# A change to a kernel

A Trainium2 kernel in Tile. Each change is traced through the code before it is run; then its result is given, and at the end why.

## The inputs

From the reference program:

~~~python
D_MODEL = 1024
BATCH = 1
SEQ = 512
DEPTH = 2
N_MIXERS = 2
MIX_WIDTH = D_MODEL
X_WIDTH = D_MODEL // 4
N_X_HEADS = 4
X_HEAD_DIM = X_WIDTH // N_X_HEADS
SEQ_MIX_WIDTH = MIX_WIDTH - X_WIDTH
LIN_HEAD_DIM = 128
N_LIN_HEADS = SEQ_MIX_WIDTH // LIN_HEAD_DIM
CONV_WIDTH = 4
CHUNK = 64
SB_HEAD_DIM = 64
N_SB_HEADS = SEQ_MIX_WIDTH // SB_HEAD_DIM
SB_BLOCK = 128
N_MEM = 256
D_FF = 4 * D_MODEL
EPS = 1e-6
N_A_LAYERS = (DEPTH + 1) // 2
N_B_LAYERS = DEPTH // 2
IN_A = 4 * SEQ_MIX_WIDTH + 2 * N_LIN_HEADS + X_WIDTH
IN_B = 3 * SEQ_MIX_WIDTH + X_WIDTH
DEPTH_2 = 1
MEM_LEN = 256
POOL_WIDTH = D_MODEL // 2
POOL_WINDOWS = (2, 4, 8, 16)
POOL_GROUPS = len(POOL_WINDOWS)
POOL_GROUP_WIDTH = POOL_WIDTH // POOL_GROUPS
DIFF_HEADS = 4
DIFF_HEAD_DIM = 64
DIFF_V_DIM = 2 * DIFF_HEAD_DIM
Q_WIDTH = DIFF_HEADS * 2 * DIFF_HEAD_DIM
ATTN_WIDTH = DIFF_HEADS * DIFF_V_DIM
MIX_WIDTH_2 = POOL_WIDTH + ATTN_WIDTH
Q_BLOCK = 128
ROPE_THETA = 10000.0
CROSS_HEADS = 4
NORM_EPS = 1e-6
def setup_inputs(seed=0):
    out = dict(first_inputs(seed))
    for name, value in second_inputs(seed + 1).items():
        if name != "x":
            out[name + "_2"] = value
    return out
def setup_inputs(seed=0):
    import zlib
    import numpy as np
    out = dict(_drawn_inputs(seed))
    spreads = {}
    factors = {'mem_norm': 3.485,
     'dt_bias_a': 8.0,
     'g_mix_2': 8.0,
     'pool_scale_2': 8.0,
     'lambda_q1_2': 8.0,
     'lambda_k1_2': 8.0,
     'lambda_q2_2': 4.113,
     'lambda_k2_2': 8.0,
     'g_subln_2': 34.511,
     'g_cross_2': 8.0,
     'g_mem_2': 8.0,
     'g_mlp_2': 16.411,
     'g_final_2': 8.03}
    for name, (base, spread) in spreads.items():
        noise = np.random.default_rng([zlib.crc32(name.encode()), seed]).standard_normal(out[name].shape)
        drawn = base * np.exp(spread * noise) if base else spread * noise
        out[name] = jnp.asarray(drawn.astype(out[name].dtype))
    for name, factor in factors.items():
        out[name] = (out[name] * factor).astype(out[name].dtype)
    return out
~~~

## The kernel

This version passes the check below. Parts that the changes do not touch are left out, as marked.

~~~python
# ... lines 1 to 5 stand in the diff
import concourse.tile as tile
from concourse import bass_utils, mybir
F32 = mybir.dt.float32
F32R = mybir.dt.float32r
BF16 = mybir.dt.bfloat16
AF = mybir.ActivationFunctionType
ALU = mybir.AluOpType
AX = mybir.AxisListType
PSUM = bass.MemoryType.PSUM
T, D, FF, M, W, P = 512, 1024, 4096, 256, 768, 128
NT = T // P
EPS = 1e-6
LIN_H, SB_H, X_H, DIFF_H = 6, 12, 4, 4
# ... lines 19 to 21 left out
TB = 3
def ws(w):
    k, n = w.shape
# ... lines 25 to 27 left out
def xs(w, kt, n):
    k, nn = w.shape
    return np.ascontiguousarray(
        w.reshape(k // (kt * P), kt, P, nn // n, n).transpose(3, 0, 2, 1, 4)
    ).reshape(nn // n, k // (kt * P), P, kt * n)
def constants():
# ... lines 34 to 46 left out
    inv = (f(10000.0) ** (-np.arange(0, dh, 2, dtype=f) / f(dh))).astype(f)
# ... lines 48 to 56 left out
def arrange(a):
# ... lines 58 to 64 left out
    cols = [np.concatenate([w[:, 4 * W:4 * W + 2 * LIN_H], pad], 1)]
    cols += [w[:, j * W + h * P:j * W + (h + 1) * P] for h in range(LIN_H) for j in range(3)]
    cols += [w[:, 4 * W + 2 * LIN_H:], w[:, 3 * W:4 * W]]
    o["wia"] = ws(np.concatenate(cols, 1))
    o["conv"] = np.ascontiguousarray(
        f["conv_w_a"][0].reshape(4, 3, LIN_H, P).transpose(3, 2, 1, 0)).reshape(P, -1)
# ... lines 71 to 78 left out
    o["wibv"] = xs(w[:, 2 * W:3 * W], 4, 256)
    for i in range(2):
        o[f"wmk{i}"] = ws(f["w_mem_kv"][i][:, :256])
        o[f"wmv{i}"] = xs(f["w_mem_kv"][i][:, 256:], 4, 256)
        o[f"wo{i}"] = xs(f["w_out"][i], 2, 512)
        o[f"wu{i}"] = ws(f["w_up"][i])
        o[f"wd{i}"] = xs(f["w_down"][i], 2, 512)
        for n in ("pre_mix", "post_mix", "pre_mlp", "post_mlp"):
            o[f"g_{n}{i}"] = f[f"norm_{n}"][i].reshape(1, D)
    o["g_mem"] = f["mem_norm"].reshape(1, D)
    w = f["w_in_2"][0]
    o["wi2"] = ws(np.concatenate([w[:, :1536], w[:, 2048:]], 1))
    o["wi2v"] = xs(w[:, 1536:2048], 2, 512)
    o["wpool"] = np.ascontiguousarray(f["w_pool_2"][0].transpose(1, 0, 2)).reshape(P, 512)
    o["pscale"] = np.ascontiguousarray(f["pool_scale_2"][0].reshape(4, P).T)
    o["lam"] = np.concatenate([f[f"lambda_{n}_2"].reshape(-1) for n in ("q1", "k1", "q2", "k2")]).reshape(1, 256)
    o["gsub"] = f["g_subln_2"].reshape(P, 1)
    o["wo2"] = xs(f["w_out_2"][0], 2, 512)
    o["wcq"] = ws(f["w_cq_2"][0])
    o["wck"] = ws(f["w_ckv_2"][0][:, :D])
    o["wcv"] = xs(f["w_ckv_2"][0][:, D:], 2, 512)
    o["wco"] = xs(f["w_co_2"][0], 2, 512)
    o["wu2"] = ws(f["w_up_2"][0])
    o["wd2"] = xs(f["w_down_2"][0], 2, 512)
    for n, s in (("mix2", "g_mix_2"), ("cross2", "g_cross_2"), ("mem2", "g_mem_2"), ("mlp2", "g_mlp_2"),
                 ("final", "g_final_2")):
        o[f"g_{n}"] = f[s].reshape(1, D)
    return {k: np.ascontiguousarray(v) for k, v in o.items()}
class Net:
    def __init__(self, ctx, tc, I, out):
        self.tc, self.nc, self.I, self.out, self.ctx = tc, tc.nc, I, out, ctx
# ... lines 110 to 116 stand in the diff
        nc.gpsimd.memset(self.mhalf, -0.5)
        self.eps = self.filled(self.cp, [P, 1], EPS, "eps")
        self.kv_next = None
# ... lines 120 to 129 stand in the diff
        t = pool.tile(list(ap.shape), F32, name=name)
        self.nc.sync.dma_start(t, ap)
        if not r:
            return t
        q = pool.tile(list(ap.shape), F32R, name=name + "r")
        self.nc.scalar.activation(q, t, AF.Copy)
        return q
    def filled(self, pool, shape, value, name, dt=F32):
        t = pool.tile(shape, F32, name=name)
        self.nc.gpsimd.memset(t, value)
        if dt == F32:
            return t
# ... lines 142 to 149 stand in the diff
    def wchunk(self, ap, into=None):
        n = ap.shape[-1]
        s = self.wp.tile([P, D], F32, name="ws", tag="ws", bufs=3)
        self.nc.sync.dma_start(s[:, :n], ap)
        if into is None:
            h = self.wp.tile([P, D], F32R, name="wh", tag="wh", bufs=WB)
            l = self.wp.tile([P, D], F32R, name="wl", tag="wl", bufs=WB)
        else:
            h, l = into
        self.split(h[:, :n], l[:, :n], s[:, :n])
        return h, l
    def mm3(self, out, lhs, rhs, start, stop):
        mm = self.nc.tensor.matmul
        mm(out, lhs[0], rhs[0], start=start, stop=False)
        mm(out, lhs[0], rhs[1], start=False, stop=False)
        mm(out, lhs[1], rhs[0], start=False, stop=stop)
    def gain(self, np_, name):
        g = np_.tile([P, D], F32, name="g", tag="g", bufs=self.gb)
        self.nc.sync.dma_start(g, self.I[name].partition_broadcast(P))
        return g
    def half(self, np_):
        return np_.tile([P, 512], F32, name="wide", tag="wide", bufs=4)
    def square_sum(self, np_, src, acc):
        junk = np_.tile([P, 512], BF16, name="junk", tag="junk")
        self.nc.scalar.activation(junk, src, AF.Square, scale=1 / 32.0, accum_out=acc)
    def rstd(self, np_, ss):
        nc = self.nc
        v = np_.tile([P, 1], F32, name="v", tag="v", bufs=4)
# ... lines 178 to 180 left out
    def norm_t(self, np_, src, g, hi, lo, t):
        nc = self.nc
        ss = np_.tile([P, 2], F32, name="ss", tag="ss", bufs=8)
        for j in range(2):
            self.square_sum(np_, src[j], ss[:, j:j + 1])
        r = self.rstd(np_, ss)
        for j in range(2):
# ... lines 188 to 194 stand in the diff
            self.split(hi[j][:, :, c], lo[j][:, :, c], tp)
    def quad(self, pool, tag, bufs):
        a = [pool.tile([P, 4, T], F32R, name=tag, tag=tag, bufs=bufs) for _ in range(4)]
        return [a[0], a[2]], [a[1], a[3]]
    def htiles(self):
        return self.quad(self.hp, "h", 4)
    def xhalves(self, t):
        return [self.x[t][:, j * 512:(j + 1) * 512] for j in range(2)]
    def prenorm(self, np_, gname, tiles):
        g = self.gain(np_, gname)
        return lambda t: self.norm_t(np_, self.xhalves(t), g, tiles[0], tiles[1], t)
    def hblk(self, h, k, cols=slice(None)):
        return h[0][k // 4][:, k % 4, cols], h[1][k // 4][:, k % 4, cols]
    def project(self, wname, blocks, h, done, ahead=0, n=T):
        todo = list(blocks)
        groups = ([todo[:ahead]] if ahead else []) + [[b] for b in todo[ahead:]]
# ... lines 211 to 217 stand in the diff
                        c = slice(k * P, (k + 1) * P)
                        self.mm3(p[:, r], (w[0][:, c], w[1][:, c]), self.hblk(h, k, r), k == 0, k == 7)
            for b, p in zip(group, pp):
                done(b, p)
    def out_gemm(self, wd, lhs, n, kt, done, tiles=range(NT), lead=0, corder=None, tag="acc", into=None):
        order = list(corder or range(wd.shape[0]))
        wc = {c: self.wchunk(wd[c], into(j) if into else None) for j, c in enumerate(order)}
        acc = {t: self.bank(tag)[:, :n] for t in tiles} if lead else {}
        def go(t, c):
            for k in range(kt):
                s = slice(k * n, (k + 1) * n)
                self.mm3(acc[t], lhs(c * kt + k, t), (wc[c][0][:, s], wc[c][1][:, s]), c == order[0] and k == 0,
                         c == order[-1] and k == kt - 1)
        for c in order[:lead]:
            for t in tiles:
                go(t, c)
        for t in tiles:
            if not lead:
                acc[t] = self.bank(tag)[:, :n]
            for c in order[lead:]:
                go(t, c)
            done(t, acc[t])
    def add_normed(self, np_, t, yg, ss):
# ... lines 241 to 245 left out
    def mix_out(self, tp, wname, mixed, gname, corder, after, lead=3, store=True):
        nc = self.nc
        g = self.gain(tp, gname) if gname else None
        y, ss, big = {}, {}, {}
        def into(j):
            if j % 2 == 0:
                big[0] = [tp.tile([P, 4, T], F32R, name="big", tag="big", bufs=8) for _ in range(2)]
            return [b[:, (j % 2) * 2:(j % 2) * 2 + 2, :].rearrange("p a n -> p (a n)") for b in big[0]]
        for nh in range(2):
# ... lines 255 to 268 left out
            self.out_gemm(self.I[wname][nh], lambda k, t: self.hblk(mixed, k, slice(t * P, (t + 1) * P)), 512, 2, done,
                          lead=lead if nh == 0 else 0 if store else 1, corder=corder, into=into if nh and store else None)
    def split_mixed(self, mix, order=range(8)):
# ... lines 272 to 280 left out
            u = [[tp.tile([P, 4, T], F32R, name="big", tag="big", bufs=8) for _ in range(2)] for _ in range(2)]
# ... lines 282 to 325 left out
    def mem_kv(self, layer, mh, kdone, vdone):
        self.project(f"wmk{layer}", range(2), mh, kdone, n=M)
        self.out_gemm(self.I[f"wmv{layer}"][0], lambda kb, t: self.hblk(mh, kb, slice(t * P, (t + 1) * P)), 256, 4,
                      vdone, tiles=range(2), tag="ps")
# ... lines 330 to 348 left out
    def attend(self, pool, np_, scores, scale, tag):
        nc = self.nc
        pt = [pool.tile([P, 2, T], F32R, name="m4", tag="m4", bufs=self.m4) for _ in range(2)]
        ps = []
# ... lines 353 to 363 left out
    def mem_attention(self, pool, np_, q, k, v, mix):
        for h in range(X_H):
# ... lines 366 to 369 left out
            self.stacked_av(lambda: self.half(np_), [(v[j][:, h], *pt[j], 0) for j in range(2)], mix[6 + b], r, "ps")
    def stacked_av(self, scratch, terms, dst, r, tag):
        nc = self.nc
        o = self.bank(tag)
        n = len(terms)
        for j, (v, ph, pl, t0) in enumerate(terms):
            vv = v.rearrange("p a d -> p (a d)")
            nc.tensor.matmul(o[:, t0:], vv, ph, start=j == 0, stop=False)
            nc.tensor.matmul(o[:, t0:], vv, pl, start=False, stop=j == n - 1)
        tmp = scratch()
        nc.scalar.activation(tmp[r, :], o[64:128, :], AF.Copy)
        nc.vector.tensor_tensor(out=dst[r, :], in0=o[0:64, :], in1=tmp[r, :], op=ALU.add)
    def mem_q(self, pool):
        a = [pool.tile([P, 2, T], F32R, name="m4", tag="m4", bufs=self.m4) for _ in range(2)]
        return a, lambda b, p: self.split(a[0][:, b, :], a[1][:, b, :], p)
    def mix_tiles(self, kp):
        return {b: kp.tile([P, T], F32, name=f"mix{b}") for b in range(8)}
    def layer0(self, h, kp, fp, dp):
        mix = self.mix_tiles(kp)
        st = {}
        def first(b, p):
            if b == 0:
                st["ba"] = self.half(fp)
# ... lines 393 to 407 stand in the diff
        k1, v1 = (self.cp.tile([P, 2, M], F32, name=n) for n in ("mk1", "mv1"))
        self.kv_next = k1, v1
        self.mem_kv(1, mh, lambda b, p: self.nc.scalar.activation(k1[:, b, :], p, AF.Copy),
                    lambda t, p: self.nc.scalar.activation(v1[:, t, :], p, AF.Copy))
        q, qd = self.mem_q(fp)
# ... lines 413 to 419 stand in the diff
        self.project("wia", range(21, 27), h, gate)
        return self.split_mixed(mix, (6, 7, 0, 1, 2, 3, 4, 5))
    def sigmoid(self, t, y):
# ... lines 423 to 426 left out
    def delta_setup(self, dp, ba):
        nc = self.nc
        self.tri = self.const("tri", dp)
        self.levels = self.const("levels", dp)
        self.onorm = self.const("onorm", dp)
        self.ones = self.filled(dp, [P, P], 1.0, "ones")
        self.lnq = self.filled(dp, [P, 1], -0.5 * math.log(128.0), "lnq")
        al = dp.tile([P, LIN_H], F32, name="al")
        nc.sync.dma_start(al, self.I["alog"].partition_broadcast(P))
        db = dp.tile([P, LIN_H], F32, name="db")
        nc.sync.dma_start(db, self.I["dtb"].partition_broadcast(P))
        nc.scalar.activation(al, al, AF.Exp)
        tp = self.bank("acc", (P, NT, P))
        for c in range(NT):
            nc.tensor.transpose(tp[:, c, :], ba[:, c * P:(c + 1) * P], self.ident)
        sh = [P, NT, LIN_H]
# ... lines 443 to 445 left out
        nc.scalar.activation(beta, tp[:, :, 0:LIN_H], AF.Exp, scale=-1.0)
# ... lines 447 to 449 left out
        nc.vector.tensor_tensor(out=a, in0=tp[:, :, LIN_H:2 * LIN_H], in1=bc(db), op=ALU.add)
# ... lines 451 to 455 left out
        nc.vector.scalar_tensor_tensor(out=g, in0=a, scalar=-1.0, in1=bc(al), op0=ALU.mult, op1=ALU.mult)
        cs = self.bank("acc")
# ... lines 458 to 464 left out
        nc.vector.tensor_tensor(out=f(ekd), in0=cs[:, 32:56], in1=f(gc), op=ALU.subtract)
        nc.scalar.activation(f(ekd), f(ekd), AF.Exp)
        self.d = dict(beta=beta, g=g, gc=gc, egc=egc, ekd=ekd, elast=elast)
# ... lines 468 to 474 stand in the diff
            nc.scalar.activation(t, t, AF.Exp, scale=-0.5)
        else:
            nc.scalar.activation(t, t, AF.Exp, scale=-0.5, bias=bias)
    def delta_head(self, dp, hd):
        nc = self.nc
        if hd == 0:
            self.conv = self.const("conv", dp)
        y = {}
        def take(b, p):
            j = (b - 1) % 3
            o = dp.tile([P, T], F32, name=f"in{j}", tag=f"in{j}", bufs=3 if j == 0 else 2)
            y[j] = o
            w = self.conv[:, (hd * 3 + j) * 4:(hd * 3 + j) * 4 + 4]
            nc.scalar.activation(o, p, AF.Copy, scale=w[:, 3:4])
# ... lines 489 to 500 stand in the diff
        big = lambda n, bufs=1: dp.tile(s3, F32, name=n, tag=n, bufs=bufs)
        col = lambda n: d[n][:, :, hd].unsqueeze(2).broadcast_to(s3)
        t4 = range(NT)
        tmp = lambda: dp.tile([P, T], F32, name="t", tag="t", bufs=TB)
        for s, b in ((k, None), (q, self.lnq)):
            rn = tmp()
            self.inv_norm(rn, s, 1.0, b)
            nc.vector.tensor_tensor(out=s, in0=s, in1=rn, op=ALU.mult)
        q, k = v3(q), v3(k)
        gb = self.bank("acc", s3)
        for c in t4:
            mm(gb[:, c, :], d["g"][:, c, hd:hd + 1].broadcast_to([P, P]), self.tri, start=True, stop=True)
        du = big("du")
# ... lines 514 to 516 left out
        nc.gpsimd.affine_select(out=du, in_=du, pattern=[[0, NT], [1, P]], compare_op=ALU.is_ge, fill=0.0, base=0,
                                channel_multiplier=-1)
        eg = v3(tmp())
        nc.scalar.activation(eg, gb, AF.Exp)
        G, Q = self.bank("acc", s3), self.bank("acc", s3)
        for c in t4:
            mm(G[:, c, :], k[:, c, :], k[:, c, :], start=True, stop=True)
        for c in t4:
            mm(Q[:, c, :], k[:, c, :], q[:, c, :], start=True, stop=True)
        intra = big("intra", 2)
        nc.vector.tensor_tensor(out=intra, in0=Q, in1=du, op=ALU.mult)
        nc.vector.tensor_tensor(out=du, in0=du, in1=col("beta"), op=ALU.mult)
        nt = big("nt", 2)
        nc.vector.tensor_tensor(out=nt, in0=G, in1=du, op=ALU.mult)
        nc.vector.tensor_tensor(out=q, in0=eg, in1=q, op=ALU.mult)
        kt, vt = self.bank("acc", s3), self.bank("acc", s3)
        for c in t4:
            nc.tensor.transpose(kt[:, c, :], k[:, c, :], self.ident)
        for c in t4:
            nc.tensor.transpose(vt[:, c, :], v3(v)[:, c, :], self.ident)
        ke, kd, vs = big("ke", 2), big("kd", 2), big("vs", 2)
# ... lines 538 to 543 stand in the diff
            cm = big("cm", 4)
# ... lines 545 to 574 stand in the diff
        for c in t4:
            mm(vp[:, c, :], U[:, c, :], vs[:, c, :], start=True, stop=S is None)
            if S is not None:
                mm(vp[:, c, :], nw[:, c, :], S, start=False, stop=True)
            vn = dp.tile([P, P], F32, name="vn", tag="vn", bufs=2)
            nc.scalar.activation(vn, vp[:, c, :], AF.Copy, scale=d["beta"][:, c, hd:hd + 1])
            if S is not None:
                mm(op[:, c, :], S, q[:, c, :], start=True, stop=False)
            mm(op[:, c, :], vn, intra[:, c, :], start=S is None, stop=True)
            if c < NT - 1:
                sp = self.bank("acc")[:, :P]
                mm(sp, kd[:, c, :], vn, start=True, stop=True)
                S2 = dp.tile([P, P], F32, name="S", tag="S", bufs=2)
                if S is None:
                    nc.vector.tensor_copy(S2, sp)
                else:
                    nc.vector.scalar_tensor_tensor(out=S2, in0=S, scalar=d["elast"][:, c, hd:hd + 1], in1=sp,
# ... lines 592 to 598 stand in the diff
        nc = self.nc
        mix = self.mix_tiles(kp)
        ntri = self.const("ntri", hp, True)
        nones = self.filled(hp, [P, P], -1.0, "nones", F32R)
        pairs = [[] for _ in range(6)]
        def take(b, p):
            a = hp.tile([P, T], F32R, name="qkh", tag="qkh", bufs=4)
            l = hp.tile([P, T], F32R, name="qkl", tag="qkl", bufs=4)
# ... lines 607 to 610 left out
            else:
                self.split(a, l, p)
            pairs[b // 2].append((a, l))
        v = {}
        def values(g):
            def done(t, p):
                v[t, g] = hp.tile([P, 4, 2, 64], F32R, name="sv", tag="sv", bufs=8)
                self.split(v[t, g][:, :, 0, :], v[t, g][:, :, 1, :], p.rearrange("p (h d) -> p h d", h=4))
            self.out_gemm(self.I["wibv"][g], lambda k, t: self.hblk(h, k, slice(t * P, (t + 1) * P)), 256, 4, done,
                          tag="ps")
        self.project("wib", range(4), h, take, 4)
        values(0)
        for b in range(6):
# ... lines 624 to 627 left out
            for j in range(2):
                hd = 2 * b + j
                self.sb_head(hp, hd, *pairs[b], [v[t, hd // 4][:, hd % 4] for t in range(NT)], mix[b], ntri, nones)
        k, vv, kd, vd = self.mem_kv_tiles(fp)
        k1, v1 = self.kv_next or (None, None)
        if k1 is None:
            mh = self.mem_norm(fp, fp, "mem", "g_mem")
            self.mem_kv(1, mh, kd, vd)
        else:
            for j in range(2):
                kd(j, k1[:, j, :])
                vd(j, v1[:, j, :])
        q, qd = self.mem_q(fp)
        self.project("wib", (12, 13), h, lambda b, p: qd(b - 12, p))
        self.mem_attention(fp, fp, q, k, vv, mix)
        return self.split_mixed(mix)
    def sb_head(self, hp, hd, k, q, v, dst, ntri, nones):
        nc = self.nc
        mm = nc.tensor.matmul
        r = slice((hd % 2) * 64, (hd % 2) * 64 + 64)
        place = {0: (0, 0), 1: (1, 0), 3: (1, 384), 2: (2, 0)}
        used = [512, 512, 256]
        n = lambda j: T - j * P
# ... lines 651 to 659 stand in the diff
            self.split(H[:, :used[i]], L[:, :used[i]], t)
            return H, L
# ... lines 662 to 668 stand in the diff
                    self.mm3(zb[i][:, o:o + n(j)], (k[0][r, kc], k[1][r, kc]), (q[0][r, qc], q[1][r, qc]), True, True)
            u = used[i]
            z = hp.tile(sh, F32, name="zs", tag="zs", bufs=4)[:, :u]
            t = hp.tile(sh, F32, name="t", tag="t", bufs=TB)[:, :u]
            nc.vector.tensor_copy(z, zb[i][:, :u])
            nc.scalar.activation(t, z, AF.Abs)
# ... lines 675 to 688 stand in the diff
                tail = tb[:, o:o + n(j)]
                mm(tail, ntri, lh[j], start=True, stop=False)
                mm(tail, ntri, ll[j], start=False, stop=j == 3)
                for b in range(j + 1, 4):
                    o2 = (b - j) * P
                    mm(tail[:, o2:], nones, lh[b], start=False, stop=False)
                    mm(tail[:, o2:], nones, ll[b], start=False, stop=b == 3)
# ... lines 696 to 707 stand in the diff
    def mixer2(self, h, kp, bp):
        nc = self.nc
        mix = self.mix_tiles(kp)
        self.ones = self.filled(bp, [P, P], 1.0, "ones")
        qk, v = {}, {}
        cos, sin, swap = self.const("cos", bp), self.const("sin", bp), self.const("swap", bp, True)
        tmp = lambda: bp.tile([P, T], F32, name="w", tag="w", bufs=8)
        def rope(b, p):
# ... lines 716 to 722 stand in the diff
            nc.vector.tensor_tensor(out=t1, in0=p, in1=cos, op=ALU.mult)
            nc.vector.tensor_tensor(out=t2, in0=sw, in1=sin, op=ALU.mult)
            nc.vector.tensor_tensor(out=t1, in0=t1, in1=t2, op=ALU.add)
            a = bp.tile([P, T], F32R, name="qh", tag="qh", bufs=4)
            l = bp.tile([P, T], F32R, name="ql", tag="ql", bufs=4)
            self.split(a, l, t1)
            qk[b] = (a, l)
        self.project("wi2", [4, 8, 5, 9], h, rope, 4)
        self.diff_setup(bp)
        def vdone(t, p):
# ... lines 733 to 739 stand in the diff
            self.diff_head(bp, hd, qk[4 + hd], qk[8 + hd], v, mix[4 + hd], tmp)
        self.pool_setup(bp)
        self.project("wi2", range(4), h, lambda b, p: self.pool_group(bp, b, p, mix[b], tmp))
        def gate(b, p):
            t = tmp()
            self.sigmoid(t, p)
            nc.vector.tensor_tensor(out=mix[b - 12], in0=mix[b - 12], in1=t, op=ALU.mult)
        self.project("wi2", range(12, 20), h, gate)
        return self.split_mixed(mix)
    def diff_setup(self, bp):
        nc = self.nc
        lm = bp.tile([P, 256], F32, name="lm")
        nc.sync.dma_start(lm, self.I["lam"].partition_broadcast(P))
        pr = bp.tile([P, 2, 64], F32, name="lpr")
        l4 = lm.rearrange("p (a b d) -> p a b d", a=2, b=2)
        nc.vector.tensor_tensor(out=pr, in0=l4[:, :, 0, :], in1=l4[:, :, 1, :], op=ALU.mult)
        s = bp.tile([P, 2], F32, name="ls")
        nc.vector.tensor_reduce(out=s, in_=pr, axis=AX.X, op=ALU.add)
        nc.scalar.activation(s, s, AF.Exp)
        self.lam = bp.tile([P, 1], F32, name="lamv")
        nc.vector.tensor_tensor(out=self.lam, in0=s[:, 0:1], in1=s[:, 1:2], op=ALU.subtract)
        nc.vector.tensor_scalar(self.lam, self.lam, LAM_INIT, None, op0=ALU.add)
        self.causal_r = self.const("causal", bp, True)
        self.ident_r = bp.tile([P, P], F32R, name="ident_r")
        nc.scalar.activation(self.ident_r, self.ident, AF.Copy)
        self.gsub = self.const("gsub", bp)
        self.gsub8 = bp.tile([P, 1], F32, name="gsub8")
# ... lines 767 to 782 stand in the diff
                nc.vector.tensor_reduce(out=m, in_=s, axis=AX.X, op=ALU.max)
                nc.vector.tensor_scalar(m, m, -0.125, None, op0=ALU.mult)
                p = tmp()[:, :n]
                z = bp.tile([P, 1], F32, name="dz", tag="dz", bufs=8)
                nc.scalar.activation(p, s, AF.Exp, bias=m, scale=0.125, accum_out=z)
                nc.vector.reciprocal(z, z)
                ps.append(p)
                zs.append(z)
            nc.vector.tensor_tensor(out=zs[1], in0=zs[1], in1=self.lam, op=ALU.mult)
# ... lines 792 to 807 stand in the diff
    def pool_setup(self, bp):
        self.icnt = self.const("icnt", bp)
        self.pscale = self.const("pscale", bp)
        self.wpl = [bp.tile([P, 512], F32R, name=n) for n in ("wplh", "wpll")]
        self.wchunk(self.I["wpool"], self.wpl)
    def pool_group(self, bp, g, p, dst, tmp):
        nc = self.nc
        w = POOL_WINDOWS[g]
        u = tmp()
        nc.scalar.activation(u, p, AF.Copy)
        cur, sh = u, 1
        while sh < w:
            nx = tmp()
            nc.vector.tensor_copy(nx[:, :sh], cur[:, :sh])
            nc.vector.tensor_tensor(out=nx[:, sh:], in0=cur[:, sh:], in1=cur[:, :T - sh], op=ALU.add)
            cur, sh = nx, sh * 2
        z = tmp()
        nc.vector.scalar_tensor_tensor(out=z[:, 16:], in0=cur[:, 16:], scalar=1.0 / w, in1=u[:, 16:], op0=ALU.mult,
                                       op1=ALU.subtract)
        nc.vector.tensor_tensor(out=z[:, :16], in0=cur[:, :16], in1=self.icnt[:, g * 16:(g + 1) * 16], op=ALU.mult)
        nc.vector.tensor_tensor(out=z[:, :16], in0=z[:, :16], in1=u[:, :16], op=ALU.subtract)
# ... lines 829 to 835 stand in the diff
    def cross2(self, xp, mixed):
        self.m4 = 9
        mh = self.mem_norm(xp, xp, "mem2", "g_mem2")
        h = self.quad(xp, "hc", 4)
        self.mix_out(xp, "wo2", mixed, None, range(4), self.prenorm(xp, "g_cross2", h), store=False)
        q, v = {}, {}
        k = [xp.tile([P, 8, M], F32R, name=f"ck{j}") for j in range(2)]
        self.project("wck", range(8), mh, lambda b, p: self.split(k[0][:, b, :], k[1][:, b, :], p), n=M)
        for t in range(2):
            v[t] = [xp.tile([P, D], F32R, name="cv", tag="cv", bufs=4) for _ in range(2)]
        mixed = self.htiles()
        for hd in range(X_H):
            if hd % 2 == 0:
                def vdone(t, p):
                    c = slice(hd * 256, hd * 256 + 512)
                    self.split(v[t][0][:, c], v[t][1][:, c], p)
                self.out_gemm(self.I["wcv"][hd // 2], lambda kb, t: self.hblk(mh, kb, slice(t * P, (t + 1) * P)), 512,
                              2, vdone, tiles=range(2), tag="ps", lead=1)
            q, qd = self.mem_q(xp)
            self.project("wcq", (2 * hd, 2 * hd + 1), h, lambda b, p: qd(b % 2, p), 0 if hd else 2)
            def scores(s, c):
                for b in range(2):
                    kb = 2 * hd + b
                    self.mm3(s, (q[0][:, b, c], q[1][:, b, c]), (k[0][:, kb, :], k[1][:, kb, :]), b == 0, b == 1)
            pt = self.attend(xp, xp, scores, 1 / 16.0, "acc")
            for b in range(2):
                kb = 2 * hd + b
                o = self.bank("acc")
                for j in range(2):
                    e = slice(kb * P, (kb + 1) * P)
                    self.mm3(o, (v[j][0][:, e], v[j][1][:, e]), pt[j], j == 0, j == 1)
                self.split(*self.hblk(mixed, kb), o)
        return mixed
def build(tc, I, out, stages="012"):
    with ExitStack() as ctx:
        net = Net(ctx, tc, I, out)
        nc = net.nc
# ... lines 873 to 912 stand in the diff
            def final(t):
                ss = tp.tile([P, 2], F32, name="ss", tag="ss", bufs=8)
                for j in range(2):
                    net.square_sum(tp, net.xhalves(t)[j], ss[:, j:j + 1])
                r = net.rstd(tp, ss)
                for j in range(2):
                    c = slice(j * 512, (j + 1) * 512)
                    y = net.half(tp)
                    nc.vector.scalar_tensor_tensor(out=y, in0=net.x[t][:, c], scalar=r, in1=g[:, c], op0=ALU.mult,
                                                   op1=ALU.mult)
                    nc.sync.dma_start(out[t * P:(t + 1) * P, c], y)
            net.mlp(tp, 2, hm, None, final)
def kernel(**inputs):
    arrays = arrange(inputs)
    nc = bacc.Bacc("TRN2", target_bir_lowering=False, num_devices=1)
    aps = {k: nc.dram_tensor(k + "_dram", v.shape, F32, kind="ExternalInput").ap() for k, v in arrays.items()}
    out = nc.dram_tensor("out_0_dram", (T, D), F32, kind="ExternalOutput").ap()
# ... lines 930 to 932 left out
    return np.asarray(r.results[0]["out_0_dram"]).reshape(1, T, D)
~~~

## The check

Each version is built for the chip and then run in the instruction-level simulator with its race detector on. The run must end, and the outputs must be finite and agree with the reference within bounds. A version can fail by a data race, a semaphore race, a deadlock, NaN or inf, wrong values, a read of memory that it has not written, or a refusal by the build. The simulator fills memory that was never written with NaN and refuses most reads of bytes that still belong to an earlier tile. Tile gives a tile its slot at its first write; tiles of one tag take their slots in the order in which the code first writes them, while other ready work may be reordered; a deadlock over slots is found when the kernel is built.

## Change 1, to the kernel above

~~~diff
--- before.py
+++ after.py
@@ -1,5 +1,5 @@
 import math
-from contextlib import ExitStack
+from contextlib import ExitStack, contextmanager
 import numpy as np
 import concourse.bacc as bacc
 import concourse.bass as bass
@@ -110,7 +110,6 @@
         nc = self.nc
         pool = lambda n, **k: ctx.enter_context(tc.tile_pool(name=n, bufs=1, **k))
         self.cp, self.wp, self.hp = pool("const"), pool("weights"), pool("acts")
-        self.ps = pool("psum", space=PSUM)
         nc.scalar.preload_act_table_set("natural_log_exp_and_others")
         self.ident = self.const("ident")
         self.mhalf = self.cp.tile([P, 1], F32, name="mhalf")
@@ -120,10 +119,11 @@
         self.m4, self.gb = 4, 2
     def pool(self, name):
         return self.tc.tile_pool(name=name, bufs=1, reuse_waits="tile")
-    def load_x(self, pool):
+    def load_x(self, pool, src=None):
+        src = src or [self.I["x"][t * P:(t + 1) * P, :] for t in range(NT)]
         self.x = [pool.tile([P, D], F32, name=f"x{t}") for t in range(NT)]
         for t in range(NT):
-            self.nc.sync.dma_start(self.x[t], self.I["x"][t * P:(t + 1) * P, :])
+            self.nc.sync.dma_start(self.x[t], src[t])
     def const(self, name, pool=None, r=False):
         ap = self.I[name]
         pool = pool or self.cp
@@ -142,8 +142,14 @@
         q = pool.tile(shape, dt, name=name + "r")
         self.nc.vector.tensor_copy(q, t)
         return q
-    def bank(self, tag="ps", shape=(P, 512)):
-        return self.ps.tile(list(shape), F32, name=tag, tag=tag, bufs=3 if tag == "ps" else 5)
+    @contextmanager
+    def psum(self, name, alias=None, **banks):
+        with self.tc.tile_pool(name="psum_" + name, bufs=1, space=PSUM, reuse_waits="tile") as pool:
+            self.ps, self.banks, self.alias = pool, banks, alias or {}
+            yield
+    def bank(self, tag, shape=(P, 512)):
+        tag = self.alias.get(tag, tag)
+        return self.ps.tile(list(shape), F32, name=tag, tag=tag, bufs=self.banks[tag])
     def split(self, hi, lo, src):
         self.nc.scalar.activation(hi, src, AF.Copy)
         self.nc.vector.tensor_tensor(out=lo, in0=src, in1=hi.bitcast(F32), op=ALU.subtract)
@@ -188,7 +194,7 @@
             y = self.half(np_)
             nc.vector.scalar_tensor_tensor(out=y, in0=src[j], scalar=r, in1=g[:, j * 512:(j + 1) * 512], op0=ALU.mult,
                                            op1=ALU.mult)
-            tp = self.bank("ps", (P, 4, P))
+            tp = self.bank("tp", (P, 4, P))
             for k in range(4):
                 nc.tensor.transpose(tp[:, k, :], y[:, k * P:(k + 1) * P], self.ident)
             c = slice(t * P, (t + 1) * P)
@@ -211,7 +217,7 @@
         for i, group in enumerate(groups):
             split = ahead and i == 0
             wc = [self.wchunk(self.I[wname][b]) for b in group]
-            pp = [self.bank("ps" if j < 3 else "acc")[:, :n] for j in range(len(group))]
+            pp = [self.bank("ps")[:, :n] for _ in group]
             for r in ([slice(0, n // 2), slice(n // 2, n)] if split else [slice(0, n)]):
                 for w, p in zip(wc, pp):
                     for k in range(8):
@@ -393,15 +399,18 @@
                 self.nc.scalar.activation(st["ba"], p, AF.Copy)
             else:
                 done0(b, p)
-        chain = self.delta_head(dp, 0)
-        done0 = chain["take"]
+        heads = [self.delta_head(dp, hd) for hd in range(LIN_H)]
+        done0 = heads[0]["take"]
         self.project("wia", range(4), h, first, 4)
         self.delta_setup(dp, st["ba"])
-        for hd in range(LIN_H):
+        for hd in range(LIN_H + 1):
+            if 0 < hd < LIN_H:
+                self.project("wia", range(1 + 3 * hd, 4 + 3 * hd), h, heads[hd]["take"])
+            if hd < LIN_H:
+                self.delta_prepare(dp, hd, heads[hd])
             if hd:
-                chain = self.delta_head(dp, hd)
-                self.project("wia", range(1 + 3 * hd, 4 + 3 * hd), h, chain["take"])
-            chain["run"](mix[hd])
+                self.delta_inverse(dp, heads[hd - 1])
+                self.delta_scan(dp, hd - 1, heads[hd - 1], mix[hd - 1])
         mh = self.mem_norm(fp, fp, "mem", "g_mem")
         k, v, kd, vd = self.mem_kv_tiles(fp)
         self.mem_kv(0, mh, kd, vd)
@@ -413,7 +422,7 @@
         self.project("wia", (19, 20), h, lambda b, p: qd(b - 19, p))
         self.mem_attention(fp, fp, q, k, v, mix)
         def gate(b, p):
-            t = dp.tile([P, T], F32, name="t", tag="t", bufs=TB)
+            t = dp.tile([P, T], F32, name="ts", tag="ts", bufs=2)
             self.sigmoid(t, p)
             self.nc.vector.tensor_tensor(out=t, in0=p, in1=t, op=ALU.mult)
             self.nc.vector.tensor_tensor(out=mix[b - 21], in0=mix[b - 21], in1=t, op=ALU.mult)
@@ -468,7 +477,7 @@
     def inv_norm(self, t, src, scale, bias):
         nc = self.nc
         nc.scalar.activation(t, src, AF.Square)
-        s = self.bank("acc")
+        s = self.bank("o")
         nc.tensor.matmul(s, self.ones, t, start=True, stop=True)
         nc.scalar.activation(t, s, AF.Ln, scale=scale, bias=self.eps)
         if bias is None:
@@ -489,12 +498,14 @@
             for s in (1, 2, 3):
                 nc.vector.scalar_tensor_tensor(out=o[:, s:], in0=p[:, :T - s], scalar=w[:, 3 - s:4 - s],
                                                in1=o[:, s:], op0=ALU.mult, op1=ALU.add)
-            t = dp.tile([P, T], F32, name="t", tag="t", bufs=TB)
+            t = dp.tile([P, T], F32, name="ts", tag="ts", bufs=2)
             self.sigmoid(t, o)
             nc.vector.tensor_tensor(out=o, in0=o, in1=t, op=ALU.mult)
-        return dict(take=take, run=lambda dst: self.delta_run(dp, hd, y[0], y[1], y[2], dst))
-    def delta_run(self, dp, hd, q, k, v, dst):
+        y["take"] = take
+        return y
+    def delta_prepare(self, dp, hd, st):
         nc, d = self.nc, self.d
+        q, k, v = (st[j] for j in range(3))
         mm = nc.tensor.matmul
         s3 = [P, NT, P]
         v3 = lambda t: t.rearrange("p (c d) -> p c d", c=NT)
@@ -538,6 +549,10 @@
         nc.vector.tensor_tensor(out=ke, in0=kt, in1=col("egc"), op=ALU.mult)
         nc.vector.tensor_tensor(out=kd, in0=kt, in1=col("ekd"), op=ALU.mult)
         nc.scalar.activation(vs, vt, AF.Copy)
+        st.update(q=q, intra=intra, nt=nt, ke=ke, kd=kd, vs=vs)
+    def delta_inverse(self, dp, st):
+        nc, mm, s3, t4, nt = self.nc, self.nc.tensor.matmul, [P, NT, P], range(NT), st["nt"]
+        big = lambda n, bufs=1: dp.tile(s3, F32, name=n, tag=n, bufs=bufs)
         X, U = big("X", 2), big("U", 2)
         eye = self.ident.unsqueeze(1).broadcast_to(s3)
         for lev in range(7):
@@ -545,30 +560,34 @@
             mask = self.levels[:, lev * P:(lev + 1) * P].unsqueeze(1).broadcast_to(s3)
             nc.gpsimd.tensor_tensor(out=cm, in0=nt, in1=mask, op=ALU.mult)
             if lev == 0:
-                tp = self.bank("acc", s3)
+                tp = self.bank("inv", s3)
                 for c in t4:
                     nc.tensor.transpose(tp[:, c, :], cm[:, c, :], self.ident)
                 nc.vector.tensor_tensor(out=X, in0=eye, in1=tp, op=ALU.subtract)
                 nc.vector.tensor_tensor(out=U, in0=eye, in1=cm, op=ALU.subtract)
                 continue
-            ap = self.bank("acc", s3)
+            ap = self.bank("inv", s3)
             for c in t4:
                 mm(ap[:, c, :], cm[:, c, :], X[:, c, :], start=True, stop=True)
             A = big("A", 3)
             nc.scalar.activation(A, ap, AF.Copy)
-            zt = self.bank("acc", s3)
+            zt = self.bank("inv", s3)
             for c in t4:
                 mm(zt[:, c, :], A[:, c, :], U[:, c, :], start=True, stop=True)
             if lev < 6:
-                z = self.bank("acc", s3)
+                z = self.bank("inv", s3)
                 for c in t4:
                     mm(z[:, c, :], U[:, c, :], A[:, c, :], start=True, stop=True)
                 nc.vector.tensor_tensor(out=X, in0=X, in1=z, op=ALU.subtract)
             nc.vector.tensor_tensor(out=U, in0=U, in1=zt, op=ALU.subtract)
+        st["U"] = U
+    def delta_scan(self, dp, hd, st, dst):
+        nc, mm, s3, t4, d = self.nc, self.nc.tensor.matmul, [P, NT, P], range(NT), self.d
+        q, intra, ke, kd, vs, U = (st[n] for n in ("q", "intra", "ke", "kd", "vs", "U"))
         wp = self.bank("acc", s3)
         for c in t4:
             mm(wp[:, c, :], ke[:, c, :], U[:, c, :], start=True, stop=True)
-        nw = big("nw")
+        nw = dp.tile(s3, F32, name="nw", tag="nw")
         nc.scalar.activation(nw, wp, AF.Copy, scale=-1.0)
         vp, op = self.bank("acc", s3), self.bank("acc", s3)
         S = None
@@ -592,7 +611,7 @@
                                                    op0=ALU.mult, op1=ALU.add)
                 S = S2
         of = op.rearrange("p c d -> p (c d)")
-        rn = tmp()
+        rn = dp.tile([P, T], F32, name="t", tag="t", bufs=TB)
         self.inv_norm(rn, of, 1 / 128.0, None)
         nc.vector.scalar_tensor_tensor(out=dst, in0=of, scalar=self.onorm, in1=rn, op0=ALU.mult, op1=ALU.mult)
     def layer1(self, h, kp, fp, hp):
@@ -651,9 +670,9 @@
         sh = [P, T]
         def views(banks):
             return {j: banks[i][:, o:o + n(j)] for j, (i, o) in place.items()}
-        def masked_split(i, t):
-            H = hp.tile(sh, F32R, name="sh", tag="sh", bufs=5)
-            L = hp.tile(sh, F32R, name="sl", tag="sl", bufs=5)
+        def masked_split(i, t, use, bufs):
+            H = hp.tile(sh, F32R, name=use + "h", tag=use + "h", bufs=bufs)
+            L = hp.tile(sh, F32R, name=use + "l", tag=use + "l", bufs=bufs)
             for j, (bi, o) in place.items():
                 if bi == i:
                     self.strictly_before(t[:, o:o + P])
@@ -662,7 +681,7 @@
         zs, lh, ll = [], [], []
         zb = {}
         for i in range(3):
-            zb[i] = self.bank("acc")
+            zb[i] = self.bank("z")
             for j, (bi, o) in place.items():
                 if bi == i:
                     kc, qc = slice(j * P, (j + 1) * P), slice(j * P, T)
@@ -675,14 +694,14 @@
             nc.scalar.activation(t, t, AF.Exp, scale=-1.0)
             nc.scalar.activation(t, t, AF.Ln, bias=1.0)
             nc.vector.scalar_tensor_tensor(out=t, in0=z, scalar=0.0, in1=t, op0=ALU.max, op1=ALU.add)
-            H, L = masked_split(i, t)
+            H, L = masked_split(i, t, "l", 4)
             zs.append(z)
             lh.append(H)
             ll.append(L)
         lh, ll = views(lh), views(ll)
         ah, al = [], []
         for i in range(3):
-            tb = self.bank("acc")
+            tb = self.bank("tail")
             for j, (bi, o) in place.items():
                 if bi != i:
                     continue
@@ -696,12 +715,12 @@
             z = zs[i]
             nc.vector.tensor_tensor(out=z, in0=tb[:, :used[i]], in1=z, op=ALU.add)
             nc.scalar.activation(z, z, AF.Exp)
-            H, L = masked_split(i, z)
+            H, L = masked_split(i, z, "a", 3)
             ah.append(H)
             al.append(L)
         ah, al = views(ah), views(al)
-        self.stacked_av(lambda: hp.tile(sh, F32, name="t", tag="t", bufs=TB),
-                        [(v[j], ah[j], al[j], j * P) for j in range(4)], dst, r, "acc")
+        self.stacked_av(lambda: hp.tile(sh, F32, name="av", tag="av"),
+                        [(v[j], ah[j], al[j], j * P) for j in range(4)], dst, r, "o")
     def strictly_before(self, t):
         self.nc.gpsimd.affine_select(out=t, in_=t, pattern=[[1, P]], compare_op=ALU.is_gt, fill=0.0, base=0,
                                      channel_multiplier=-1)
@@ -716,7 +735,7 @@
             raw = bp.tile([P, T], F32R, name="rh", tag="rh", bufs=2)
             rl = bp.tile([P, T], F32R, name="rl", tag="rl", bufs=2)
             self.split(raw, rl, p)
-            sw = self.bank("acc")
+            sw = self.bank("sw")
             nc.tensor.matmul(sw, swap, raw, start=True, stop=False)
             nc.tensor.matmul(sw, swap, rl, start=False, stop=True)
             t1, t2 = tmp(), tmp()
@@ -733,7 +752,7 @@
             v[t] = [bp.tile([P, 512], F32R, name="dv", tag="dv", bufs=8) for _ in range(2)]
             self.split(v[t][0], v[t][1], p)
         self.out_gemm(self.I["wi2v"][0], lambda k, t: self.hblk(h, k, slice(t * P, (t + 1) * P)), 512, 2, vdone,
-                      lead=1, tag="acc")
+                      tag="ps")
         for hd in range(DIFF_H):
             if hd >= 2:
                 self.project("wi2", [4 + hd, 8 + hd], h, rope)
@@ -767,16 +786,14 @@
         nc.vector.tensor_scalar(self.gsub8, self.gsub, 1.0 - LAM_INIT, None, op0=ALU.mult)
     def diff_head(self, bp, hd, q, k, v, dst, tmp):
         nc = self.nc
-        at = {}
-        for j in range(NT):
-            at[j] = [bp.tile([P, T - j * P], F32R, name="at", tag=f"at{j}{w}", bufs=2) for w in range(2)]
+        at = [bp.tile([P, 4, T], F32R, name="at", tag="at", bufs=3) for _ in range(2)]
         for b in range(NT):
             n = (b + 1) * P
             tq = slice(b * P, (b + 1) * P)
             ps, zs = [], []
             for c in range(2):
                 r = slice(c * 64, c * 64 + 64)
-                s = self.bank("acc")[:, :n]
+                s = self.bank("s")[:, :n]
                 self.mm3(s, (q[0][r, tq], q[1][r, tq]), (k[0][r, :n], k[1][r, :n]), True, False)
                 nc.tensor.matmul(s[:, b * P:], self.ident_r, self.causal_r, start=False, stop=True)
                 m = bp.tile([P, 1], F32, name="mx", tag="mx", bufs=8)
@@ -792,16 +809,14 @@
             nc.vector.tensor_scalar(ps[1], ps[1], zs[1], None, op0=ALU.mult)
             nc.vector.scalar_tensor_tensor(out=ps[0], in0=ps[0], scalar=zs[0], in1=ps[1], op0=ALU.mult,
                                            op1=ALU.subtract)
-            av = self.bank("acc")
+            av = self.bank("a")
             for j in range(b + 1):
                 nc.tensor.transpose(av[:, j * P:(j + 1) * P], ps[0][:, j * P:(j + 1) * P], self.ident)
-            for j in range(b + 1):
-                o = (b - j) * P
-                self.split(at[j][0][:, o:o + P], at[j][1][:, o:o + P], av[:, j * P:(j + 1) * P])
-        o = self.bank("acc")
+            self.split(at[0][:, :b + 1, tq], at[1][:, :b + 1, tq], av[:, :n].rearrange("p (j q) -> p j q", j=b + 1))
+        o = self.bank("o")
         e = slice(hd * P, (hd + 1) * P)
         for j in range(NT):
-            self.mm3(o[:, j * P:], (v[j][0][:, e], v[j][1][:, e]), at[j], j == 0, j == NT - 1)
+            self.mm3(o[:, j * P:], (v[j][0][:, e], v[j][1][:, e]), (at[0][:, j, j * P:], at[1][:, j, j * P:]), j == 0, j == NT - 1)
         rn = tmp()
         self.inv_norm(rn, o, 1 / 128.0, None)
         nc.vector.scalar_tensor_tensor(out=dst, in0=o, scalar=self.gsub8, in1=rn, op0=ALU.mult, op1=ALU.mult)
@@ -829,7 +844,7 @@
         zh = bp.tile([P, T], F32R, name="rh", tag="rh", bufs=2)
         zl = bp.tile([P, T], F32R, name="rl", tag="rl", bufs=2)
         self.split(zh, zl, z)
-        o = self.bank("acc")
+        o = self.bank("o")
         c = slice(g * P, (g + 1) * P)
         self.mm3(o, (self.wpl[0][:, c], self.wpl[1][:, c]), (zh, zl), True, True)
         nc.scalar.activation(dst, o, AF.Copy, scale=self.pscale[:, g:g + 1])
@@ -873,40 +888,48 @@
         pre = {0: "g_pre_mix0", 1: "g_pre_mix1", 2: "g_mix2"}
         store = lambda t: nc.sync.dma_start(out[t * P:(t + 1) * P, :], net.x[t])
         s0 = int(stages[0])
+        mixbanks = [({"tp": "ps", "o": "acc"}, dict(ps=2, inv=3, acc=3)),
+                    ({"tp": "ps"}, dict(ps=3, z=2, tail=2, o=1))]
         h = net.htiles()
-        with net.pool("start") as np_:
+        with net.pool("start") as np_, net.psum("start", tp=8):
             net.load_x(np_)
             norm = net.prenorm(np_, pre[s0], h)
             for t in range(NT):
                 norm(t)
-        if s0:
-            net.load_x(net.cp)
+        dram = ctx.enter_context(tc.tile_pool(name="dram", bufs=1, space=bass.MemoryType.DRAM))
+        kept = None
         for i in range(2):
             if str(i) not in stages:
                 continue
-            with net.pool(f"keep{i}") as kp, net.pool(f"fill{i}") as fp, net.pool(f"mixer{i}") as dp:
+            with net.pool(f"keep{i}") as kp, net.pool(f"fill{i}") as fp, net.pool(f"mixer{i}") as dp, \
+                    net.psum(f"mixer{i}", *mixbanks[i][:1], **mixbanks[i][1]):
                 net.gb = 1
                 mixed = (net.layer0, net.layer1)[i](h, kp, fp, dp)
                 net.gb = 2
-            if i == 0:
-                net.load_x(ctx.enter_context(tc.tile_pool(name="x", bufs=1, side="right", reuse_waits="tile")))
-            with net.pool(f"tail{i}") as tp:
+            with net.pool(f"tail{i}") as tp, net.psum(f"tail{i}", {"ps": "acc"}, acc=6, tp=2):
+                net.load_x(tp, kept)
                 hm = net.quad(tp, "big", 8)
                 net.mix_out(tp, f"wo{i}", mixed, f"g_post_mix{i}", (3, 0, 1, 2) if i == 0 else range(4),
                             net.prenorm(tp, f"g_pre_mlp{i}", hm))
                 if str(i + 1) in stages:
                     h = net.htiles()
-                    after = net.prenorm(tp, pre[i + 1], h)
+                    norm = net.prenorm(tp, pre[i + 1], h)
+                    kept = [dram.tile([P, D], F32, name=f"kept{i}_{t}") for t in range(NT)]
+                    def after(t):
+                        norm(t)
+                        nc.sync.dma_start(kept[t], net.x[t])
                 else:
                     after = store
                 net.mlp(tp, i, hm, f"g_post_mlp{i}", after)
         if "2" not in stages:
             return
-        with net.pool("keep2") as kp, net.pool("mixer2") as bp:
+        with net.pool("keep2") as kp, net.pool("mixer2") as bp, \
+                net.psum("mixer2", {"tp": "ps"}, ps=2, sw=1, s=2, a=1, o=2):
             mixed = net.mixer2(h, kp, bp)
-        with net.pool("cross") as xp:
+        net.load_x(ctx.enter_context(tc.tile_pool(name="x", bufs=1, side="right", reuse_waits="tile")), kept)
+        with net.pool("cross") as xp, net.psum("cross", acc=4, tp=1, ps=3):
             mixed = net.cross2(xp, mixed)
-        with net.pool("tail2") as tp:
+        with net.pool("tail2") as tp, net.psum("tail2", {"ps": "acc"}, acc=6, tp=2):
             hm = net.quad(tp, "big", 8)
             net.mix_out(tp, "wco", mixed, None, range(4), net.prenorm(tp, "g_mlp2", hm))
             g = net.gain(tp, "g_final")
~~~

### Trace

1. Hunks in order.
- `load_x(pool, src)`: x may come from DRAM copies.
- `psum`/`bank`: a PSUM pool per phase, tags with aliases and counts.
- `norm_t`: tag "tp".
- `project`: every group member takes "ps".
- `layer0`: six head states, with prepare, inverse and scan skewed by one head; tag "ts" (2).
- `inv_norm`: tag "o".
- delta code: split in three functions, with "inv" banks.
- `sb_head`: tags lh/ll (4), ah/al (3), av (1), and banks z, tail, o.
- `rope`: "sw". `vdone` GEMM: `lead=1, tag="acc"` becomes `tag="ps"`.
- `diff_head`: `at` becomes two [P,4,T] tiles, bufs 3; banks s, a, o.
- `pool_group`: "o".
- `build`: bank maps, `kept` DRAM tiles, x reloaded per phase.

2. Bank totals. start 8; mixer0 2+3+3=8; mixer1 3+2+2+1=8; tails 6+2=8; mixer2 2+1+2+1+2=8; cross 4+1+3=8. Each fills the eight 2 KiB banks. In mixer0 "o" and "tp" alias to acc and ps. In the tails, "ps" aliases to acc. The printed calls all resolve. Lines 353-363 and the mlp body are left out.

3. Can `project(..., 4)` finish with ps=2? First trip, r = first half: p0 and p1 take the slots and p2 waits. The second-half matmuls of p0 are not first writes, and their weights and h are available. They may be moved ahead, then `done(b, p)` reads p0 and its slot frees for p2. A weight slot frees the same way. It closes for ps=2 and ps=3.

4. Delta skew. hd=0: prepare(0). hd=1: project, prepare(1), inverse(0), scan(0). hd=6: only inverse(5), scan(5). The tiles crossing the gap are q (in0, 3 slots) and intra, nt, ke, kd, vs (2 slots each). Head 2 first writes them after scan(0), so at most two generations live. `take` uses its own `hd`, and `self.conv` is set by head 0's call. `st.update(...)` and `st["U"] = U` define every name the scan reads.

5. Mixer0 acc=3. Prepare: gb, G, Q, then kt takes gb's slot after `eg` and du have read it, and vt takes Q's after intra. Scan: wp, vp, op; wp frees after `nw`, then sp uses that slot each trip. The last inv_norm finds a slot while op is live. In the inverse, ap, zt and z fit inv=3. No cycle.

6. `sb_head`: three lh/ll in 4 slots, three ah/al in 3. zb with 2 slots: the third waits for `tensor_copy(z, zb[i])` of the first. tb is similar. The stacked output is read before the next head's "o". The old shared 5-slot tags grow by 8 KiB, plus 2 for av, against 16 KiB of x no longer resident. This closes.

7. `diff_head`: does any matmul read unwritten `at`? Row j gets column blocks b=j..3 from `:b + 1, tq`; the read is `[:, j, j*P:]`, exactly those. At b=3 the view of av is [P,4,128]. With 3 slots, the next head's second tile waits for this head's mm3, whose operands are complete. o plus inv_norm's s fit o=2.

8. DRAM copies: `kept[t]` is written after norm(t) from net.x[t], and the next `load_x` reads the same tile. Tile tracks the DRAM pool tiles and generates the waits. The first tail gets kept=None and reads input x. Both close.

9. The changed `wi2v` GEMM. `xs(w[:,1536:2048], 2, 512)` has k=1024, kt=2, so wd.shape[0]=4 chunks. `wc = {c: self.wchunk(...)}` asks for four wh/wl pairs, since `into` is None. With lead=0 the loop is t=0: c0,c1,c2,c3; then t=1, up to t=3. Chunk c0 is last read by t=3. Is WB at least 4? Its line is left out, so it is bounded from the passing kernel's space.

10. The passing cross phase, in KiB per partition from printed tiles:
- h: 4×8=32
- ws: 3×4=12
- mk1 and mv1 in cp: 4, ident 0.5
- x: 16
- m4: 9×4=36
- hc: 4×8=32
- ck: 2×8=16
- cv: 4×4=16
- g: 2×4=8
- wide: 8
- junk: 1

The sum is 181.5 KiB = 185,856 bytes. Each WB unit adds wh and wl, 8 KiB. The Trainium skill's SBUF page gives about 208 KiB usable (212,992 bytes). WB=3 gives 205.5 KiB = 210,432 bytes and fits. WB=4 gives 213.5 KiB = 218,624 bytes and does not. The passing code therefore implies WB at most 3. This agrees with `lead` being nonzero or `into` given in every other printed four-chunk GEMM.

11. Trace with three pairs. c0, c1, c2 occupy wh/wl. The first write of c3 waits until c0, the earliest, is released, and that needs the c0 matmuls of t=0,1,2,3. t=0 and t=1 take the two ps slots and can run c0..c2. t=2's first write needs the slot of acc[0]. acc[0] frees only after `done(0, acc[0])`, which needs c3. So c3 waits on c0's reader at t=2, that reader waits on acc[0], and acc[0] waits on c3.

12. Can reordering break it? Freeing c1 or c2 early also needs t=2 and t=3. Only four banks would let all c0 reads run, and mixer2 has `ps=2`. In the old form `lead=1` ran c0 over four of five acc banks, which released c0 before c3 was required. The reorder escape of step 3 does not exist here, because every remaining ready matmul belongs to acc[0] or acc[1] and runs out at c2.

13. Other space: mixer0 grows by 4 KiB for "ts". Left-out allocations there prevent an exact total, so a space refusal remains possible but is not shown. Cross keeps its sum, with x loaded before it.

14. Ranking: the slot cycle in the mixer2 value GEMM holds on every schedule with WB at most 3, and the scheduler meets it while building. A mixer0 space refusal is the weaker alternative. No ordering or value fault was found. The forecast is a deadlock over wh/wl and ps slots.

Verdict before the run: it deadlocks (chance of passing: 10 in 100).

### Result

The version deadlocked.

~~~text
DeadlockException: Deadlock detected!
Tile wh_12156 (needed by I-12158, InstActivation from kernel.py::154) is waiting for a slot of tag 'wh' (without tag= or offset=, a tile's tag is its name) of pool 'weights' (bufs=3); all of that tag's slots are held by wh_12138, wh_12144, wh_12150.
Tile ws_12826 (needed by I-12827, InstDMACopy from kernel.py::159) is waiting for a slot of tag 'ws' (without tag= or offset=, a tile's tag is its name) of pool 'weights' (bufs=3); all of that tag's slots are held by ws_12154, ws_12580, ws_12627.
Tile ps_12218 (needed by I-12219, InstMatmult from kernel.py::169) is waiting for a slot of tag 'ps' (without tag= or offset=, a tile's tag is its name) of pool 'psum_mixer2' (bufs=2); all of that tag's slots are held by ps_12160, ps_12189.
Tile s_12461 (needed by I-12462, InstMatmult from kernel.py::169) is waiting for a slot of tag 's' (without tag= or offset=, a tile's tag is its name) of pool 'psum_mixer2' (bufs=2); all of that tag's slots are held by s_12430, s_12442.
If the tiles on a line above must be live at the same time, raise bufs= for their tag or give some of them another tag.
  line 953, in kernel: with tile.TileContext(nc) as tc:
~~~

## Trying a fix

Step 11 found this cycle: `wh_12156` is chunk c3, the three held `wh` tiles are c0 to c2, and `ps_12218` is t=2, behind t=0 and t=1. Two tiles per GEMM, with `lead=1`, release c0 using two banks and keep the new bank map.

~~~diff
--- before.py
+++ after.py
@@ -752,6 +752,7 @@
             v[t] = [bp.tile([P, 512], F32R, name="dv", tag="dv", bufs=8) for _ in range(2)]
             self.split(v[t][0], v[t][1], p)
-        self.out_gemm(self.I["wi2v"][0], lambda k, t: self.hblk(h, k, slice(t * P, (t + 1) * P)), 512, 2, vdone,
-                      tag="ps")
+        for ts in (range(2), range(2, NT)):
+            self.out_gemm(self.I["wi2v"][0], lambda k, t: self.hblk(h, k, slice(t * P, (t + 1) * P)), 512, 2, vdone,
+                          tiles=ts, lead=1, tag="ps")
         for hd in range(DIFF_H):
             if hd >= 2:
~~~

Each call has four chunks, three weight pairs and two accumulators. Both c0 products precede the need for c3, so c0 is released in code order. The weights are read twice, but no tag or space total grows. The remaining risk is a fault hidden behind this one: cross now has four `acc` banks, one `tp` bank and a reloaded x, and the left-out lines of `attend` and `mix_out` use them. Chance of passing: 80 in 100.

The patched version passed the check.

The run confirms that two banks and three weight pairs suffice when each call covers two row tiles; it ran in the simulator, not on a chip. The patch cures the fault and keeps the new bank map. It gives up the single load and split of the four chunks, which now happen twice. `lead=1` was not tested apart from the grouping. Another place is the `mixer2` bank map, given four banks for this GEMM; that was not run.

## Why change 1 failed

The deciding rule, shown by the code and the message, is that a slot returns only after its tile's last reader. For a weight chunk that reader is the last row tile of the call; for an accumulator it is `done`, which follows the last chunk.

In the passing kernel `lead=1` ran chunk 0 over four of five "acc" banks, which freed its slot before chunk 3 was required.

On a chip. The build stops while the instructions are being ordered, so no program exists and nothing reaches a chip.

The trace in hindsight. Steps 9 to 11 decided it: four chunks, at most three weight slots, two 'ps' banks and no lead. WB was a left-out line. Step 10 bounded it by a space sum that recounts to 181.5 KiB, with WB=4 reaching 213.5 KiB, and the message confirms bufs=3.

Step 12 is false where it says "every remaining ready matmul belongs to acc[0] or acc[1]". Both 's' slots were already held, so score matmuls of `diff_head` were issued too. They free neither 'wh' nor 'ps', and the cycle stands.

The patched version settles the doubts of steps 3, 5 to 8 and 13: those parts are unchanged there, the `project(..., 4)` call of `mixer2` with two 'ps' banks included, and it builds and runs.

To carry over. When a change drops `lead` or moves a GEMM to a tag with fewer PSUM banks, compare its up-front weight chunks with the weight slots; if chunks exceed slots, check that every row tile of the call can use the first chunk without waiting for a PSUM bank that another accumulator of the call must give back, since no accumulator is finished before the last chunk is loaded.
